# A change to a kernel

A Trainium2 kernel in Tile for eight cores. Each change is traced through the code before it is run; then its result is given, and at the end why.

## The inputs

From the reference program:

~~~python
D_MODEL = 1024
BATCH = 1
SEQ = 1024
DEPTH = 1
HEAD_DIM = 64
DSA_HEADS = 8
DIFF_HEADS = 4
DIFF_DIM = 64
IDX_HEADS = 8
IDX_DIM = 64
TOPK_MAX = 256
D_FF = 4 * D_MODEL
ROPE_THETA = 10000.0
EPS = 1e-6
Q_BLOCK = 128
NEG = -1e30
DSA_W = DSA_HEADS * HEAD_DIM
DIFF_W = DIFF_HEADS * 2 * DIFF_DIM
MIX_W = DSA_W + DIFF_W
IN_SIZES = (DSA_W, DSA_W, DSA_W,
            IDX_HEADS * IDX_DIM, IDX_DIM, IDX_HEADS,
            DIFF_W, DIFF_W, DIFF_W)
IN_COLS = int(sum(IN_SIZES))
SPLIT_POINTS = tuple(int(v) for v in np.cumsum(IN_SIZES)[:-1])
kernel_name = "hybrid_dsa_diffattn_sandwich_block"
f32 = jnp.float32
_drawn_inputs = setup_float32
def setup_float32(seed: int = 0) -> dict:
    key = jax.random.key(0)
    ks = jax.random.split(key, 16)
    nrm = jax.random.normal
    x = nrm(ks[0], (BATCH, SEQ, D_MODEL), f32)
    w_in = nrm(ks[1], (DEPTH, D_MODEL, IN_COLS), f32) * D_MODEL ** -0.5
    w_out = nrm(ks[2], (DEPTH, MIX_W, D_MODEL), f32) * MIX_W ** -0.5
    w_up = nrm(ks[3], (DEPTH, D_MODEL, D_FF), f32) * D_MODEL ** -0.5
    w_down = nrm(ks[4], (DEPTH, D_FF, D_MODEL), f32) * D_FF ** -0.5
    g_pre_mix = 1.0 + 0.02 * nrm(ks[5], (DEPTH, D_MODEL), f32)
    g_post_mix = 1.0 + 0.02 * nrm(ks[6], (DEPTH, D_MODEL), f32)
    g_pre_mlp = 1.0 + 0.02 * nrm(ks[7], (DEPTH, D_MODEL), f32)
    g_post_mlp = 1.0 + 0.02 * nrm(ks[8], (DEPTH, D_MODEL), f32)
    g_diff_sub = 1.0 + 0.02 * nrm(ks[9], (DEPTH, 2 * DIFF_DIM), f32)
    lambda_q1 = 0.1 * nrm(ks[10], (DEPTH, DIFF_DIM), f32)
    lambda_k1 = 0.1 * nrm(ks[11], (DEPTH, DIFF_DIM), f32)
    lambda_q2 = 0.1 * nrm(ks[12], (DEPTH, DIFF_DIM), f32)
    lambda_k2 = 0.1 * nrm(ks[13], (DEPTH, DIFF_DIM), f32)
    return {"x": x, "w_in": w_in, "w_out": w_out, "w_up": w_up, "w_down": w_down,
            "g_pre_mix": g_pre_mix, "g_post_mix": g_post_mix,
            "g_pre_mlp": g_pre_mlp, "g_post_mlp": g_post_mlp,
            "g_diff_sub": g_diff_sub,
            "lambda_q1": lambda_q1, "lambda_k1": lambda_k1,
            "lambda_q2": lambda_q2, "lambda_k2": lambda_k2}
def setup_float32(seed=0):
    import zlib
    import numpy as np
    out = dict(_drawn_inputs(seed))
    spreads = {}
    factors = {'g_post_mix': 3.651,
     'g_pre_mlp': 13.243,
     'g_post_mlp': 19.133,
     'g_diff_sub': 3.414,
     'lambda_q1': 8.0,
     'lambda_q2': 2.841}
    for name, (base, spread) in spreads.items():
        noise = np.random.default_rng([zlib.crc32(name.encode()), seed]).standard_normal(out[name].shape)
        drawn = base * np.exp(spread * noise) if base else spread * noise
        out[name] = __import__('jax').numpy.asarray(drawn.astype(out[name].dtype))
    for name, factor in factors.items():
        out[name] = (out[name] * factor).astype(out[name].dtype)
    return out
def setup_inputs():
    return {k: jnp.asarray(v).astype(jnp.bfloat16) for k, v in setup_float32(0).items()}
~~~

## The kernel

This version passes the check below. Parts that the changes do not touch are left out, as marked.

~~~python
import math
import ml_dtypes
import numpy as np
import concourse.bass as bass
import concourse.tile as tile
from concourse import mybir
BF = mybir.dt.bfloat16
F32 = mybir.dt.float32
F16 = mybir.dt.float16
ALU = mybir.AluOpType
ACTF = mybir.ActivationFunctionType
AX = mybir.AxisListType
S = 1024
D = 1024
OQA, OKA, OVA, OQI, OKI, OWI, OQD, OKD, OVD = 0, 512, 1024, 1536, 2048, 2112, 2120, 2632, 3144
TOPK = 256
NROUND = 13
SAFE = (60.0 * 8.0) ** 2
EPS = 1e-6
BIGM = 1e30
BIGC = 30000.0
GROUPS = [list(range(8))]
def input_shard_spec():
    return {}
def _consts():
    bf = ml_dtypes.bfloat16
    inv = 1.0 / (10000.0 ** (np.arange(0, 64, 2, dtype=np.float32) / 64))
    ang = np.arange(S, dtype=np.float32)[:, None] * inv[None, :]
    cos, sin = np.cos(ang), np.sin(ang)
    cs = np.stack([np.tile(cos, (1, 4)), np.tile(sin, (1, 4))], 1)
    csn = np.concatenate([cos, cos, -sin, sin], 1)
    rot = np.zeros((128, 128), np.float32)
    for b in range(2):
        for d in range(32):
            rot[64 * b + d, 64 * b + d + 32] = -1.0
            rot[64 * b + d + 32, 64 * b + d] = 1.0
    pos = np.arange(128)[None, :] * 8 + np.arange(8)[:, None]
    caus = np.where(np.arange(S)[None, None, :] <= pos[:, :, None], 0.0, -BIGC)
    cs_k = cs.reshape(8, 128, 2, 128).transpose(1, 0, 2, 3)
    cs_o = csn.reshape(128, 8, 128).transpose(1, 0, 2)
    idn = np.stack([np.eye(128), rot.T], 1)
    c = {"csk": cs_k, "cso": cs_o, "caus": caus, "idn": idn}
    return {k: np.ascontiguousarray(v).astype(bf) for k, v in c.items()}
def kernel(tc: tile.TileContext, ins: dict, outs: list) -> None:
    nc = tc.nc
    out = outs[0]
    C = {k: nc.inline_tensor(v, name=k + "_const") for k, v in _consts().items()}
    pid = nc.partition_id()
    x = ins["x"][0]
    w_in = ins["w_in"][0].rearrange("(k p) c -> p k c", p=128)
    w_out = ins["w_out"][0].rearrange("(k p) c -> p k c", p=128)
    w_up = ins["w_up"][0].rearrange("(k p) c -> p k c", p=128)
    w_down = ins["w_down"][0].rearrange("(k p) c -> p k c", p=128)
    ld = nc.sync.dma_start
    lda = nc.scalar.dma_start
    ldp = nc.gpsimd.dma_start
    V, A, P, G = nc.vector, nc.scalar, nc.tensor, nc.gpsimd
    from contextlib import ExitStack
    es = ExitStack()
    with es:
        cst = es.enter_context(tc.sbuf_pool(name="cst", bufs=1))
        big = es.enter_context(tc.sbuf_pool(name="big", bufs=1))
        ps = es.enter_context(tc.psum_pool(name="ps", bufs=1))
        KB = 1024
        def T(name, shape, dt, kb):
            return big.tile(shape, dt, name=name, offset=int(kb * KB))
        def psA(name, dt=F32, n=1024):
            return ps.tile([128, n], dt, name=name, tag="A", bufs=2)
        def after(inst, prev):
            tc.add_manual_dep(inst.ins, prev.ins.name, mybir.DependencyInfo(mybir.DependencyClass.NoSync, mybir.DependencyReason.DATA), reason="order")
        def psB(name, dt=F32, n=512):
            return ps.tile([128, n], dt, name=name, tag="B", bufs=4)
        idn = cst.tile([128, 2, 128], BF, name="idn")
        ld(out=idn[:], in_=C["idn"][:])
        ident, rotT = idn[:, 0, :], idn[:, 1, :]
        g2 = cst.tile([17, 128], BF, name="g2")
        lda(out=g2[0:8, :], in_=ins["g_pre_mix"][0].rearrange("(k p) -> k p", p=128))
        lda(out=g2[8:16, :], in_=ins["g_pre_mlp"][0].rearrange("(k p) -> k p", p=128))
        lda(out=g2[16:17, :], in_=ins["g_diff_sub"][0:1, :])
        xs = [T(f"x{t}", [128, D], BF, 2 * t) for t in range(8)]
        for t in range(8):
            ld(out=xs[t][:], in_=x[128 * t : 128 * t + 128, :])
        wkv = T("wkv", [128, 8, 256], BF, 42)
        for j, off in enumerate((OKA, OKD)):
            ld(out=wkv[:, :, 64 * j : 64 * j + 64], in_=w_in[:, :, bass.ds(pid * 64 + off, 64)])
        csk = T("csk", [128, 8, 2, 128], BF, 64)
        ld(out=csk[:], in_=C["csk"][:])
        widx = T("widx", [128, 8, 584], BF, 32)
        ld(out=widx[:], in_=w_in[:, :, OQI : OQI + 584])
        xo = cst.tile([128, D], BF, name="xo")
        ld(out=xo[:], in_=x.rearrange("(i r) d -> i r d", r=8)[:, bass.ds(pid, 1), :])
        cson = cst.tile([128, 128], BF, name="cson")
        ld(out=cson[:], in_=C["cso"][bass.ds(pid, 1), :, :])
        for j, off in enumerate((OVA, OVD)):
            ld(out=wkv[:, :, 128 + 64 * j : 192 + 64 * j], in_=w_in[:, :, bass.ds(pid * 64 + off, 64)])
        caus = cst.tile([128, S], BF, name="caus")
        ld(out=caus[:], in_=C["caus"][bass.ds(pid, 1), :, :])
        wqs = []
        for a, off in enumerate((OQA, OQD)):
            w = T(f"wq{a}", [128, 8, 512], BF, 112 + 8 * a)
            ld(out=w[:], in_=w_in[:, :, off : off + 512])
            wqs.append(w)
        ones = cst.tile([128, 128], BF, name="ones")
        V.memset(ones[:], 1.0)
        mhalf = cst.tile([128, 8], F32, name="mhalf")
        V.memset(mhalf[:], -0.5)
        def rsqrt(dst, ms):
            G.tensor_tensor(out=dst, in0=ms, in1=mhalf[:, 0 : ms.shape[-1]], op=ALU.pow)
        def rsqrt_eps(dst, ms):
            V.tensor_scalar(out=ms, in0=ms, scalar1=EPS, scalar2=None, op0=ALU.add)
            rsqrt(dst, ms)
        jks = []
        def mean_sq(dst, src, n, w=None):
            w = w or src.shape[-1]
            jk = T(f"junk{len(jks)}", [128, w], BF, 82)
            jks.append(jk)
            return A.activation(out=jk[:], in_=src, func=ACTF.Square, scale=float(n) ** -0.5, accum_out=dst)
        pe_order = ExitStack()
        pe_order.enter_context(tc.manual_schedule(engines={mybir.EngineType.PE}))
        def warm(n):
            pw_ = psB("warm")
            for _ in range(n):
                P.matmul(pw_[:], lhsT=ones[:], rhs=xo[:, 0:512], start=True, stop=True)
        pw0 = psB("warm0")
        for _ in range(44):
            P.matmul(pw0[:, 0:128], lhsT=ones[:], rhs=ones[:], start=True, stop=True)
        pg = psB("pg", BF)
        P.transpose(out=pg[:, 0:17], in_=g2[:], identity=ident[0:17, 0:17])
        gT = cst.tile([128, 17], F32, name="gT")
        V.tensor_copy(out=gT[:], in_=pg[:, 0:17])
        ssk = cst.tile([128, 8], F32, name="ssk")
        rk = cst.tile([128, 8], F32, name="rk")
        hT = T("hT", [128, 8, S], BF, 16)
        csr = T("csr", [128, 2, S], BF, 84)
        def xt(hf, ks):
            for k in ks:
                pt = psA("pt", BF, 512) if k % 4 == 3 else psB("pt", BF)
                for j in range(4):
                    P.transpose(out=pt[:, 128 * j : 128 * j + 128], in_=xs[4 * hf + j][:, 128 * k : 128 * k + 128], identity=ident)
                dst = hT[:, k, 512 * hf : 512 * hf + 512]
                V.tensor_scalar(out=dst, in0=pt[:], scalar1=gT[:, k : k + 1], scalar2=None, op0=ALU.mult)
        for hf in range(2):
            for j in range(4):
                mean_sq(ssk[:, 4 * hf + j : 4 * hf + j + 1], xs[4 * hf + j][:], D)
            rsqrt_eps(rk[:, 4 * hf : 4 * hf + 4], ssk[:, 4 * hf : 4 * hf + 4])
        csr_act = [None, None]
        def csr_half(hf):
            dr = T(f"dr{hf}", [128, 4, 128], BF, 92 + hf)
            for j in range(4):
                V.tensor_scalar(out=dr[:, j, :], in0=ident, scalar1=rk[:, 4 * hf + j : 4 * hf + j + 1], scalar2=None, op0=ALU.mult)
            pc = psA("pc")
            for a in range(2):
                for j in range(4):
                    P.matmul(pc[:, 512 * a + 128 * j : 512 * a + 128 * j + 128], lhsT=csk[:, 4 * hf + j, a, :], rhs=dr[:, j, :], start=True, stop=True)
            csr_act[hf] = A.activation(out=csr[:, :, 512 * hf : 512 * hf + 512], in_=pc[:].rearrange("p (a s) -> p a s", a=2), func=ACTF.Copy)
        rix = [0]
        def rope_t(dst, raw_ps, hf):
            i = rix[0] % 3
            rix[0] += 1
            raw = T(f"raw{rix[0]}", [128, 512], BF, 70.5 + 3 * i)
            t1 = T(f"rt1{rix[0]}", [128, 512], BF, 71.5 + 3 * i)
            t2 = T(f"rt2{rix[0]}", [128, 512], BF, 72.5 + 3 * i)
            sl = slice(512 * hf, 512 * hf + 512)
            A.activation(out=raw[:], in_=raw_ps, func=ACTF.Copy)
            def finish():
                rp = psB("rot")
                P.matmul(rp[:], lhsT=rotT, rhs=raw[:], start=True, stop=True)
                V.tensor_tensor(out=t1[:], in0=raw[:], in1=csr[:, 0, sl], op=ALU.mult)
                V.tensor_tensor(out=t2[:], in0=rp[:], in1=csr[:, 1, sl], op=ALU.mult)
                V.tensor_tensor(out=dst, in0=t1[:], in1=t2[:], op=ALU.add)
            return finish
        def gather(dst, src):
            with tc.collective(replica_groups=GROUPS, shared_outs=[dst[:]], sems=1) as cc:
                (recv,) = cc.sems
                inc = cc.remote_dma_broadcast_einops(dst[:], src[:], remote_sem=recv, repeat="R p f -> S p R f")
                cc.wait_inc(recv, inc, acquire=[dst[:]])
        VW = 1042
# ... lines 178 to 180 left out
        vm = T("vm", [128, VW], BF, 68)
        kiT = T("kiT", [128, S], BF, 80)
        wkd = T("wkd", [128, 8, 2, 64], BF, 46)
        def kproj(hf):
            pk = psB("pk")[:]
            for k in range(8):
                P.matmul(pk, lhsT=wkv[:, k, 0:128], rhs=hT[:, k, 512 * hf : 512 * hf + 512], start=(k == 0), stop=(k == 7))
            return rope_t(km[:, 512 * hf : 512 * hf + 512], pk, hf)
        def kiproj(hf):
            pk = psB("pki")[:]
            for k in range(8):
                P.matmul(pk, lhsT=wkd[:, k, :, :].rearrange("p a c -> p (a c)"), rhs=hT[:, k, 512 * hf : 512 * hf + 512], start=(k == 0), stop=(k == 7))
            return rope_t(kiT[:, 512 * hf : 512 * hf + 512], pk, hf)
        vmv = vm[:, 0:1040].rearrange("p (t a d) -> p t a d", t=8, a=2)
        G.memset(vm[:], 1.0)
        def vproj(t):
            for k in range(8):
                P.matmul(pvs[t][:, 128 * (t % 4) : 128 * (t % 4) + 128], lhsT=hT[:, k, 128 * t : 128 * t + 128], rhs=wkv[:, k, 128:256], start=(k == 0), stop=(k == 7))
        def vstore(t):
            A.activation(out=vmv[:, t, :, 0:64], in_=pvs[t][:, 128 * (t % 4) : 128 * (t % 4) + 128].rearrange("p (a d) -> p a d", a=2), func=ACTF.Copy, scale=rk[:, t : t + 1])
        xt(0, range(8))
        xt(1, range(5))
        fk0 = kproj(0)
        xt(1, range(5, 8))
        csr_half(0)
        fk1 = kproj(1)
        fk0()
        hTo = cst.tile([128, 8, 128], BF, name="hTo")
        for kk in range(2):
            pt = psB("pto", BF)
            for j in range(4):
                c = 512 * kk + 128 * j
                P.transpose(out=pt[:, 128 * j : 128 * j + 128], in_=xo[:, c : c + 128], identity=ident)
            V.tensor_tensor(
                out=hTo[:, 4 * kk : 4 * kk + 4, :],
                in0=pt[:].rearrange("p (j s) -> p j s", j=4),
                in1=gT[:, 4 * kk : 4 * kk + 4].unsqueeze(2).to_broadcast([128, 4, 128]),
                op=ALU.mult,
            )
        csr_half(1)
        fk1()
        gather(kvK, km)
        ksq = T("ksq", [128, S], BF, 53)
        A.activation(out=ksq[:], in_=km[:], func=ACTF.Square)
        sso = cst.tile([128, 1], F32, name="sso")
        after(mean_sq(sso[:], xo[:], D), csr_act[0])
        rso = cst.tile([128, 1], F32, name="rso")
        rsqrt_eps(rso[:], sso[:])
        dro = cst.tile([128, 128], BF, name="dro")
        G.tensor_scalar(out=dro[:], in0=ident, scalar1=rso[:], scalar2=None, op0=ALU.mult)
        def rope_n(dst, raw_ps, nm, kb, E=V):
            raw = T("rn" + nm, [128, 8, 64], BF, kb)
            t1 = T("rn1" + nm, [128, 8, 64], BF, kb + 1)
            t2 = T("rn2" + nm, [128, 8, 64], BF, kb + 2)
            A.activation(out=raw[:].rearrange("p h d -> p (h d)"), in_=raw_ps, func=ACTF.Copy, scale=rso[:])
            E.tensor_tensor(out=t1[:], in0=raw[:], in1=cson[:, 0:64].unsqueeze(1).to_broadcast([128, 8, 64]), op=ALU.mult)
            for b in range(2):
                E.tensor_tensor(
                    out=t2[:, :, 32 * b : 32 * b + 32],
                    in0=raw[:, :, 32 - 32 * b : 64 - 32 * b],
                    in1=cson[:, 64 + 32 * b : 96 + 32 * b].unsqueeze(1).to_broadcast([128, 8, 32]),
                    op=ALU.mult,
                )
            return E.tensor_tensor(out=dst, in0=t1[:], in1=t2[:], op=ALU.add)
        pq = psB("pqi")
        for k in range(8):
            P.matmul(pq[:], lhsT=hTo[:, k, :], rhs=widx[:, k, 0:512], start=(k == 0), stop=(k == 7))
        qin = T("qin", [128, 8, 64], BF, 55)
        rope_n(qin[:], pq[:], "i", 56)
        pw = psB("pw")
        for k in range(8):
            P.matmul(pw[:, 0:8], lhsT=hTo[:, k, :], rhs=widx[:, k, 576:584], start=(k == 0), stop=(k == 7))
        wix = cst.tile([128, 8], F32, name="wix")
        V.tensor_copy(out=wix[:], in_=pw[:, 0:8])
        dgw = cst.tile([128, 8, 128], BF, name="dgw")
        for h in range(8):
            if h < 4:
                A.activation(out=dgw[:, h, :], in_=ident, func=ACTF.Copy, scale=wix[:, h : h + 1])
            else:
                G.tensor_scalar(out=dgw[:, h, :], in0=ident, scalar1=wix[:, h : h + 1], scalar2=None, op0=ALU.mult)
        wkd_copy = G.tensor_copy(out=wkd[:], in_=widx[:, :, 512:576].unsqueeze(2).to_broadcast([128, 8, 2, 64]))
        fi0 = kiproj(0)
        pn = psA("pn")
        for n in range(2):
            P.matmul(pn[:, 512 * n : 512 * n + 512], lhsT=ones[:], rhs=ksq[:, 512 * n : 512 * n + 512], start=True, stop=True)
        V.tensor_reduce(out=vm[:, 1040:1041], in_=pn[:], axis=AX.X, op=ALU.max)
        fi1 = kiproj(1)
        fi0()
        qiT = cst.tile([128, 4, 128], BF, name="qiT")
        pt = psB("ptqi", BF)
        for m in range(4):
            P.transpose(out=pt[:, 128 * m : 128 * m + 128], in_=qin[:, 2 * m : 2 * m + 2, :].rearrange("p h d -> p (h d)"), identity=ident)
        V.tensor_copy(out=qiT[:].rearrange("p a b -> p (a b)"), in_=pt[:])
        qn = T("qn", [128, 8, 2, 64], BF, 76.5)
        def qproj(a):
            pq2 = psB("pq2")
            for k in range(8):
                P.matmul(pq2[:], lhsT=hTo[:, k, :], rhs=wqs[a][:, k, :], start=(k == 0), stop=(k == 7))
                if k == 3 and a == 0:
                    fi1()
            return rope_n(qn[:, :, a, :], pq2[:], f"q{a}", 73.5 - 3 * a, V if a == 0 else G)
        qproj(0)
        pvs = {}
        pvs[0] = pvs[1] = psA("pv")
        psc = psA("psc")
        def logits(m):
            pls = [[psB("pl") for _ in range(2)] for _ in range(2)]
            rl = [[T(f"rl{m}_{n}_{b}", [128, 512], BF, 88 + 4 * (m % 2) + 2 * n + b) for b in range(2)] for n in range(2)]
            for n in range(2):
                for b in range(2):
                    P.matmul(pls[n][b][:], lhsT=qiT[64 * b : 64 * b + 64, m, :], rhs=kiT[64 * b : 64 * b + 64, 512 * n : 512 * n + 512], start=True, stop=True)
            for n in range(2):
                A.activation(out=rl[n][0][:], in_=pls[n][0][:], func=ACTF.Relu)
                V.tensor_scalar(out=rl[n][1][:], in0=pls[n][1][:], scalar1=0.0, scalar2=None, op0=ALU.max)
            return rl
        def weigh(m, rl):
            for n in range(2):
                for b in range(2):
                    P.matmul(psc[:, 512 * n : 512 * n + 512], lhsT=dgw[:, 2 * m + b, :], rhs=rl[n][b][:], start=(m == 0 and b == 0), stop=(m == 3 and b == 1))
        rls = [logits(0)]
        vproj(0)
        vproj(1)
        for m in range(4):
            if m < 3:
                rls.append(logits(m + 1))
            weigh(m, rls[m])
        for t in range(2):
            vstore(t)
        q1_done = qproj(1)
        for tt in range(2, 8, 2):
            pvs[tt] = pvs[tt + 1] = psB("pvb")
            for t in (tt, tt + 1):
                vproj(t)
            for t in (tt, tt + 1):
                vstore(t)
        gather(kvV, vm)
        qT = cst.tile([128, 8, 128], BF, name="qT")
        pt = psB("ptq", BF, 1024)
        for r in range(8):
            P.transpose(out=pt[:, 128 * r : 128 * r + 128], in_=qn[:, r, :, :].rearrange("p a d -> p (a d)"), identity=ident)
        A.activation(out=qT[:].rearrange("p a b -> p (a b)"), in_=pt[:], func=ACTF.Copy)
        amax = cst.tile([128, 1], F32, name="amax")
        V.tensor_reduce(out=amax[:], in_=psc[:], axis=AX.X, op=ALU.max, apply_absolute_value=True)
        bnd = cst.tile([128, 1], F32, name="bnd")
        V.tensor_scalar(out=bnd[:], in0=amax[:], scalar1=1.001, scalar2=1e-20, op0=ALU.mult, op1=ALU.add)
        ibnd = cst.tile([128, 1], F32, name="ibnd")
        V.reciprocal(out=ibnd[:], in_=bnd[:])
        sc = T("sc", [128, S], F16, 0)
        sc_inst = V.scalar_tensor_tensor(out=sc[:], in0=psc[:], scalar=ibnd[:], in1=caus[:], op0=ALU.mult, op1=ALU.add)
        dumpd = T("dumpd", [128, S], BF, 4)
        step = [2.003 / 2.0 ** (i + 1) for i in range(NROUND)]
        th = cst.tile([128, 1], F32, name="th", bufs=3)
        V.memset(th[:], -1.0 + step[0])
        def sm(name):
            return cst.tile([128, 1], F32, name=name, bufs=3)
        t_round = []
        for i in range(NROUND):
            last = i == NROUND - 1
            cd, qs, tn = sm("cd"), sm("qs"), sm("th")
            V.tensor_scalar(out=dumpd[:], in0=sc[:], scalar1=th[:], scalar2=None, op0=ALU.is_ge, op1=ALU.add, accum_out=cd[:])
            V.tensor_scalar(out=qs[:], in0=cd[:], scalar1=TOPK - 0.5, scalar2=step[i], op0=ALU.is_ge, op1=ALU.mult)
            t_round.append(V.tensor_scalar(out=tn[:], in0=th[:], scalar1=qs[:], scalar2=step[i] if last else step[i + 1], op0=ALU.add, op1=ALU.subtract))
            th = tn
        lo, hi = th, sm("hi")
        V.tensor_scalar(out=hi[:], in0=lo[:], scalar1=step[-1], scalar2=None, op0=ALU.add)
        def late(inst):
            after(inst, wkd_copy)
        lmb = cst.tile([128, 4, 64], BF, name="lmb")
        for j, n in enumerate(("lambda_q1", "lambda_k1", "lambda_q2", "lambda_k2")):
            late(ldp(out=lmb[:, j, :], in_=ins[n][0:1, :].to_broadcast([128, 64])))
        gpm = cst.tile([128, D], BF, name="gpm")
        late(ldp(out=gpm[:], in_=ins["g_post_mix"][0:1, :].to_broadcast([128, D])))
        gpl = cst.tile([128, D], BF, name="gpl")
        late(ldp(out=gpl[:], in_=ins["g_post_mlp"][0:1, :].to_broadcast([128, D])))
        lpr = cst.tile([128, 2, 64], F32, name="lpr")
        G.tensor_tensor(out=lpr[:], in0=lmb[:, 0:4:2, :], in1=lmb[:, 1:4:2, :], op=ALU.mult)
        def later(inst):
            after(inst, sc_inst)
            return inst
        rob = cst.tile([128, 1], BF, name="rob")
        later(V.tensor_copy(out=rob[:], in_=rso[:]))
        rinv = cst.tile([128, 1], F32, name="rinv")
        V.reciprocal(out=rinv[:], in_=rob[:])
        lsm = cst.tile([128, 2], F32, name="lsm")
        later(V.tensor_reduce(out=lsm[:], in_=lpr[:], axis=AX.X, op=ALU.add))
        lex = cst.tile([128, 2], F32, name="lex")
        A.activation(out=lex[:], in_=lsm[:], func=ACTF.Exp)
        lam = cst.tile([128, 1], F32, name="lam")
        lam_init = 0.8 - 0.6 * math.exp(0.0)
        V.scalar_tensor_tensor(out=lam[:], in0=lex[:, 0:1], scalar=lam_init, in1=lex[:, 1:2], op0=ALU.add, op1=ALU.subtract)
        gs8 = cst.tile([128, 1], F32, name="gs8")
        G.tensor_scalar(out=gs8[:], in0=gT[:, 16:17], scalar1=1.0 - lam_init, scalar2=None, op0=ALU.mult)
        qsq = T("qsq", [128, 16, 64], BF, 82)
        qn3 = qn[:].rearrange("p r a d -> p (r a) d")
        G.tensor_tensor(out=qsq[:], in0=qn3, in1=qn3, op=ALU.mult)
        qss = T("qss", [128, 16, 32], F32, 94)
        G.tensor_tensor(out=qss[:], in0=qsq[:, :, 0:32], in1=qsq[:, :, 32:64], op=ALU.add)
        w = 16
        while w:
            qss_done = G.tensor_tensor(out=qss[:, :, 0:w], in0=qss[:, :, 0:w], in1=qss[:, :, w : 2 * w], op=ALU.add)
            w //= 2
        mix = cst.tile([128, D], BF, name="mix")
        PTs = T("PT", [128, 2, 8, 2, 4, 128], BF, 96)
        PT = [PTs[:, g] for g in range(2)]
        for g in range(2):
            for kb in range(1, 8):
                after(G.memset(PT[g][:, kb, :, :, 0 : 16 * kb], 0.0), q1_done if g == 0 else qss_done)
        def combine(g, os):
            ri = cst.tile([128, 2, 2], F32, name="ri", bufs=2)
            ri2 = cst.tile([128, 2], F32, name="ri2", bufs=2)
            dt2 = cst.tile([128, 2, 2, 64], F32, name="dt2", bufs=2)
            od = cst.tile([128, 2, 2, 64], F32, name="od", bufs=2)
            for h, o in enumerate(os):
                V.reciprocal(out=ri[:, h, :], in_=o[:, :, 0, 64])
                V.tensor_tensor(out=ri2[:, h : h + 1], in0=ri[:, h, 1:2], in1=lam[:], op=ALU.mult)
                A.activation(out=dt2[:, h, :, :], in_=o[:, 1, :, 0:64], func=ACTF.Copy, scale=ri2[:, h : h + 1])
                V.scalar_tensor_tensor(out=od[:, h, :, :], in0=o[:, 0, :, 0:64], scalar=ri[:, h, 0:1], in1=dt2[:, h, :, :], op0=ALU.mult, op1=ALU.subtract)
            ss = cst.tile([128, 2], F32, name="dss", bufs=2)
            djk = cst.tile([128, 128], BF, name="djk")
            for h in range(2):
                A.activation(out=djk[:], in_=od[:, h, :, :].rearrange("p a d -> p (a d)"), func=ACTF.Square, scale=128.0**-0.5, accum_out=ss[:, h : h + 1])
            rs = cst.tile([128, 2], F32, name="drs", bufs=2)
            rsqrt_eps(rs[:], ss[:])
            for h in range(2):
                c = 512 + 256 * g + 128 * h
                V.tensor_scalar(out=mix[:, c : c + 128], in0=od[:, h, :, :].rearrange("p a d -> p (a d)"), scalar1=rs[:, h : h + 1], scalar2=None, op0=ALU.mult)
        def pv_diff(g):
            accs = [psB("accd") for _ in range(2)]
            for j in range(4):
                h0 = 2 * ((4 * g + j) // 2)
# ... lines 411 to 421 left out
            combs[g] = [a[:, 0:260].rearrange("p (c a d) -> p c a d", c=2, a=2) for a in accs]
        combs = [None, None]
        def scores(g, kb):
            q0 = 16 * kb
            n = 128 - q0
            st = psA("st")
            sv = st[:].rearrange("p (a z) -> p a z", a=2)[:, :, 0 : 4 * n].rearrange("p a (j n) -> p a j n", j=4)
            for j in range(4):
                r = 4 * g + j
                for a in range(2):
                    P.matmul(sv[:, a, j, :], lhsT=kvK[64 * a : 64 * a + 64, r, 128 * kb : 128 * kb + 128], rhs=qT[64 * a : 64 * a + 64, r, q0:128], start=(a == 0 or j == 0), stop=(a == 0))
            P.matmul(sv[:, 1, :, 0:16], lhsT=caus[:, 128 * kb : 128 * kb + 128], rhs=ident[:, q0 : q0 + 16].unsqueeze(1).to_broadcast([128, 4, 16]), start=False, stop=True)
            A.activation(out=PT[g][:, kb, :, :, q0:128], in_=sv, func=ACTF.Exp, scale=0.125)
        for kb in range(8):
            scores(0, kb)
            warm(2 if kb < 4 else 1)
        qmx = cst.tile([128, 1], BF, name="qmx")
        after(V.tensor_reduce(out=qmx[:], in_=qss[:, :, 0], axis=AX.X, op=ALU.max), t_round[9])
        pqm = psB("pqm", BF)
        P.transpose(out=pqm[0:1, 0:128], in_=qmx[:], identity=ident)
        qn2 = cst.tile([1, 1], F32, name="qn2")
        V.tensor_reduce(out=qn2[:], in_=pqm[0:1, 0:128], axis=AX.X, op=ALU.max)
        pvd = pv_diff(0)
        for kb in range(8):
            scores(1, kb)
            next(pvd)
        next(pvd, None)
        cs = sm("cs")
        gt = T("gt", [128, S], BF, 10)
        V.tensor_scalar(out=gt[:], in0=sc[:], scalar1=hi[:], scalar2=None, op0=ALU.is_ge, op1=ALU.add, accum_out=cs[:])
        ge = T("ge", [128, S], BF, 8)
        V.tensor_scalar(out=ge[:], in0=sc[:], scalar1=lo[:], scalar2=None, op0=ALU.is_ge)
        room = sm("room")
        V.tensor_scalar(out=room[:], in0=cs[:], scalar1=-1.0, scalar2=TOPK + 0.5, op0=ALU.mult, op1=ALU.add)
        cum = T("cum", [128, S], F16, 12)
        se = T("se", [128, S], BF, 2)
        sel = T("sel", [128, S], BF, 6)
        selT = T("selT", [128, 8, 128], BF, 92)
        for n in range(2):
            sl = slice(512 * n, 512 * n + 512)
            V.tensor_tensor_scan(out=cum[:, sl], data0=ge[:, sl], data1=gt[:, sl], initial=0.0 if n == 0 else cum[:, 511:512], op0=ALU.add, op1=ALU.subtract)
            V.scalar_tensor_tensor(out=se[:, sl], in0=cum[:, sl], scalar=room[:], in1=ge[:, sl], op0=ALU.is_le, op1=ALU.mult)
            V.tensor_tensor(out=sel[:, sl], in0=se[:, sl], in1=gt[:, sl], op=ALU.max)
            ptm = psB("ptm", BF)
            for j in range(4):
                c = 512 * n + 128 * j
                P.transpose(out=ptm[:, 128 * j : 128 * j + 128], in_=sel[:, c : c + 128], identity=ident)
            V.tensor_copy(out=selT[:, 4 * n : 4 * n + 4, :], in_=ptm[:].rearrange("p (j s) -> p j s", j=4))
        def masks(g):
            for kb in range(8):
                q0 = 16 * kb
                pa = PT[g][:, kb, 0, :, q0:128]
                V.tensor_tensor(out=pa, in0=pa, in1=selT[:, kb, q0:128].unsqueeze(1).to_broadcast([128, 4, 128 - q0]), op=ALU.mult)
        def dsa_norm(g, av):
            ra = cst.tile([128, 4], F32, name="ra", bufs=2)
            V.reciprocal(out=ra[:], in_=av[:, :, 64])
            V.tensor_tensor(out=mix[:, 256 * g : 256 * g + 256].rearrange("p (j d) -> p j d", j=4), in0=av[:, :, 0:64], in1=ra[:].unsqueeze(2).to_broadcast([128, 4, 64]), op=ALU.mult)
        def pv_dsa(g):
            acc = psB("acca")
            for kb in range(8):
                for j in range(4):
                    r = 4 * g + j
                    P.matmul(acc[:, 65 * j : 65 * j + 65], lhsT=PT[g][:, kb, 0, j, :], rhs=kvV[:, r, 130 * kb : 130 * kb + 65], start=(kb == 0 and j == 0), stop=(kb == 7 and j == 3))
            return acc[:, 0:260].rearrange("p (j d) -> p j d", j=4)
        combine(0, combs[0])
        for _ in pv_diff(1):
# ... lines 488 to 492 left out
        kn2 = cst.tile([1, 1], F32, name="kn2")
        V.tensor_reduce(out=kn2[:], in_=kvV[0:1, :, 1040], axis=AX.X, op=ALU.max)
        flag = cst.tile([1, 1], mybir.dt.int32, name="flag")
        V.tensor_scalar(out=flag[:], in0=qn2[:], scalar1=kn2[:], scalar2=SAFE, op0=ALU.mult, op1=ALU.is_le)
# ... lines 497 to 500 left out
        with tc.If(fv < 1):
# ... lines 502 to 513 left out
            with tc.For_i(0, 2, 1) as a:
                with tc.For_i(0, 8, 1) as r:
# ... lines 516 to 518 left out
                    mx = cst.tile([128, 1], F32, name="mx")
# ... lines 520 to 565 left out
        mixT = cst.tile([128, 8, 128], BF, name="mixT")
# ... lines 567 to 577 left out
        yss = cst.tile([128, 2], F32, name="yss")
# ... lines 579 to 585 left out
        yms = cst.tile([128, 1], F32, name="yms")
        V.tensor_scalar(out=yms[:], in0=yss[:, 0:1], scalar1=yss[:, 1:2], scalar2=EPS, op0=ALU.add, op1=ALU.add)
        yrs = cst.tile([128, 1], F32, name="yrs")
# ... lines 589 to 594 left out
        a1T = cst.tile([128, 8, 128], BF, name="a1T")
# ... lines 596 to 620 left out
        after(V.scalar_tensor_tensor(out=x1[:], in0=y[:], scalar=yrs[:], in1=gpm[:], op0=ALU.mult, op1=ALU.mult), a1_lastv)
        V.tensor_tensor(out=x1[:], in0=x1[:], in1=xo[:], op=ALU.add)
        ss1 = cst.tile([128, 1], F32, name="ss1")
        jk1 = T("jk1", [128, D], BF, 140)
        jk1_act = A.activation(out=jk1[:], in_=x1[:], func=ACTF.Square, scale=float(D) ** -0.5, accum_out=ss1[:])
        r1 = cst.tile([128, 1], F32, name="r1")
        rsqrt_eps(r1[:], ss1[:])
        rho = cst.tile([128, 1], F32, name="rho")
        V.tensor_tensor(out=rho[:], in0=r1[:], in1=rinv[:], op=ALU.mult)
        irho = cst.tile([128, 1], F32, name="irho")
        V.reciprocal(out=irho[:], in_=rho[:])
        irho2 = cst.tile([128, 1], F32, name="irho2")
        V.tensor_tensor(out=irho2[:], in0=irho[:], in1=irho[:], op=ALU.mult)
        zeps = cst.tile([128, 1], F32, name="zeps")
        V.scalar_tensor_tensor(out=zeps[:], in0=irho2[:], scalar=EPS, in1=irho2[:], op0=ALU.mult, op1=ALU.mult)
        y2 = psA("y2")
        zss = cst.tile([128, 2], F32, name="zss")
# ... lines 638 to 644 left out
        zms = cst.tile([128, 1], F32, name="zms")
        V.tensor_scalar(out=zms[:], in0=zss[:, 0:1], scalar1=zss[:, 1:2], scalar2=zeps[:], op0=ALU.add, op1=ALU.add)
        zrs = cst.tile([128, 1], F32, name="zrs")
# ... lines 648 to 658 left out
~~~

## The check

Each version is built for the chip and then run in the instruction-level simulator with its race detector on. The run must end, and the outputs must be finite and agree with the reference within bounds. A version can fail by a data race, a semaphore race, a deadlock, NaN or inf, wrong values, a read of memory that it has not written, or a refusal by the build. The simulator fills memory that was never written with NaN and refuses most reads of bytes that still belong to an earlier tile. Tile gives a tile its slot at its first write; tiles of one tag take their slots in the order in which the code first writes them, while other ready work may be reordered; a deadlock over slots is found when the kernel is built.

## Change 1, to the kernel above

~~~diff
--- before.py
+++ after.py
@@ -68,8 +68,12 @@
             return ps.tile([128, n], dt, name=name, tag="A", bufs=2)
         def after(inst, prev):
             tc.add_manual_dep(inst.ins, prev.ins.name, mybir.DependencyInfo(mybir.DependencyClass.NoSync, mybir.DependencyReason.DATA), reason="order")
-        def psB(name, dt=F32, n=512):
-            return ps.tile([128, n], dt, name=name, tag="B", bufs=4)
+        ring = [[0, 1, 2, 3], 0]
+        def psB(name, dt=F32, n=512, slot=None):
+            if slot is None:
+                slot = ring[0][ring[1] % len(ring[0])]
+                ring[1] += 1
+            return ps.tile([128, n], dt, name=name, tag=f"B{slot}", bufs=1)
         idn = cst.tile([128, 2, 128], BF, name="idn")
         ld(out=idn[:], in_=C["idn"][:])
         ident, rotT = idn[:, 0, :], idn[:, 1, :]
@@ -83,18 +87,20 @@
         wkv = T("wkv", [128, 8, 256], BF, 42)
         for j, off in enumerate((OKA, OKD)):
             ld(out=wkv[:, :, 64 * j : 64 * j + 64], in_=w_in[:, :, bass.ds(pid * 64 + off, 64)])
+        xo = cst.tile([128, D], BF, name="xo")
+        ld(out=xo[:], in_=x.rearrange("(i r) d -> i r d", r=8)[:, bass.ds(pid, 1), :])
         csk = T("csk", [128, 8, 2, 128], BF, 64)
         ld(out=csk[:], in_=C["csk"][:])
         widx = T("widx", [128, 8, 584], BF, 32)
         ld(out=widx[:], in_=w_in[:, :, OQI : OQI + 584])
-        xo = cst.tile([128, D], BF, name="xo")
-        ld(out=xo[:], in_=x.rearrange("(i r) d -> i r d", r=8)[:, bass.ds(pid, 1), :])
         cson = cst.tile([128, 128], BF, name="cson")
         ld(out=cson[:], in_=C["cso"][bass.ds(pid, 1), :, :])
         for j, off in enumerate((OVA, OVD)):
             ld(out=wkv[:, :, 128 + 64 * j : 192 + 64 * j], in_=w_in[:, :, bass.ds(pid * 64 + off, 64)])
         caus = cst.tile([128, S], BF, name="caus")
         ld(out=caus[:], in_=C["caus"][bass.ds(pid, 1), :, :])
+        cauz = cst.tile([128, S], BF, name="cauz")
+        V.tensor_scalar(out=cauz[:], in0=caus[:], scalar1=0.5 * BIGC, scalar2=2 * BIGM / BIGC, op0=ALU.add, op1=ALU.mult)
         wqs = []
         for a, off in enumerate((OQA, OQD)):
             w = T(f"wq{a}", [128, 8, 512], BF, 112 + 8 * a)
@@ -102,6 +108,9 @@
             wqs.append(w)
         ones = cst.tile([128, 128], BF, name="ones")
         V.memset(ones[:], 1.0)
+        hlv = cst.tile([128, NROUND], F32, name="hlv")
+        for i in range(NROUND):
+            V.memset(hlv[:, i : i + 1], 2.003 / 2.0 ** (i + 1))
         mhalf = cst.tile([128, 8], F32, name="mhalf")
         V.memset(mhalf[:], -0.5)
         def rsqrt(dst, ms):
@@ -117,8 +126,8 @@
             return A.activation(out=jk[:], in_=src, func=ACTF.Square, scale=float(n) ** -0.5, accum_out=dst)
         pe_order = ExitStack()
         pe_order.enter_context(tc.manual_schedule(engines={mybir.EngineType.PE}))
-        def warm(n):
-            pw_ = psB("warm")
+        def warm(n, slot=None):
+            pw_ = psB("warm", slot=slot)
             for _ in range(n):
                 P.matmul(pw_[:], lhsT=ones[:], rhs=xo[:, 0:512], start=True, stop=True)
         pw0 = psB("warm0")
@@ -141,7 +150,7 @@
                 V.tensor_scalar(out=dst, in0=pt[:], scalar1=gT[:, k : k + 1], scalar2=None, op0=ALU.mult)
         for hf in range(2):
             for j in range(4):
-                mean_sq(ssk[:, 4 * hf + j : 4 * hf + j + 1], xs[4 * hf + j][:], D)
+                sq_last = mean_sq(ssk[:, 4 * hf + j : 4 * hf + j + 1], xs[4 * hf + j][:], D)
             rsqrt_eps(rk[:, 4 * hf : 4 * hf + 4], ssk[:, 4 * hf : 4 * hf + 4])
         csr_act = [None, None]
         def csr_half(hf):
@@ -154,6 +163,7 @@
                     P.matmul(pc[:, 512 * a + 128 * j : 512 * a + 128 * j + 128], lhsT=csk[:, 4 * hf + j, a, :], rhs=dr[:, j, :], start=True, stop=True)
             csr_act[hf] = A.activation(out=csr[:, :, 512 * hf : 512 * hf + 512], in_=pc[:].rearrange("p (a s) -> p a s", a=2), func=ACTF.Copy)
         rix = [0]
+        raws = []
         def rope_t(dst, raw_ps, hf):
             i = rix[0] % 3
             rix[0] += 1
@@ -161,7 +171,9 @@
             t1 = T(f"rt1{rix[0]}", [128, 512], BF, 71.5 + 3 * i)
             t2 = T(f"rt2{rix[0]}", [128, 512], BF, 72.5 + 3 * i)
             sl = slice(512 * hf, 512 * hf + 512)
-            A.activation(out=raw[:], in_=raw_ps, func=ACTF.Copy)
+            raw_act = A.activation(out=raw[:], in_=raw_ps, func=ACTF.Copy)
+            after(raw_act, sq_last)
+            raws.append(raw_act)
             def finish():
                 rp = psB("rot")
                 P.matmul(rp[:], lhsT=rotT, rhs=raw[:], start=True, stop=True)
@@ -186,10 +198,13 @@
             for k in range(8):
                 P.matmul(pk, lhsT=wkv[:, k, 0:128], rhs=hT[:, k, 512 * hf : 512 * hf + 512], start=(k == 0), stop=(k == 7))
             return rope_t(km[:, 512 * hf : 512 * hf + 512], pk, hf)
-        def kiproj(hf):
+        def kiproj(hf, mid=()):
             pk = psB("pki")[:]
             for k in range(8):
                 P.matmul(pk, lhsT=wkd[:, k, :, :].rearrange("p a c -> p (a c)"), rhs=hT[:, k, 512 * hf : 512 * hf + 512], start=(k == 0), stop=(k == 7))
+                if k == 3:
+                    for f in mid:
+                        f()
             return rope_t(kiT[:, 512 * hf : 512 * hf + 512], pk, hf)
         vmv = vm[:, 0:1040].rearrange("p (t a d) -> p t a d", t=8, a=2)
         G.memset(vm[:], 1.0)
@@ -203,8 +218,6 @@
         fk0 = kproj(0)
         xt(1, range(5, 8))
         csr_half(0)
-        fk1 = kproj(1)
-        fk0()
         hTo = cst.tile([128, 8, 128], BF, name="hTo")
         for kk in range(2):
             pt = psB("pto", BF)
@@ -217,8 +230,17 @@
                 in1=gT[:, 4 * kk : 4 * kk + 4].unsqueeze(2).to_broadcast([128, 4, 128]),
                 op=ALU.mult,
             )
+        fk1 = kproj(1)
+        fk0()
         csr_half(1)
-        fk1()
+        pq = psB("pqi")
+        for k in range(8):
+            P.matmul(pq[:], lhsT=hTo[:, k, :], rhs=widx[:, k, 0:512], start=(k == 0), stop=(k == 7))
+            if k == 3:
+                fk1()
+        pw = psB("pw")
+        for k in range(8):
+            P.matmul(pw[:, 0:8], lhsT=hTo[:, k, :], rhs=widx[:, k, 576:584], start=(k == 0), stop=(k == 7))
         gather(kvK, km)
         ksq = T("ksq", [128, S], BF, 53)
         A.activation(out=ksq[:], in_=km[:], func=ACTF.Square)
@@ -242,35 +264,29 @@
                     op=ALU.mult,
                 )
             return E.tensor_tensor(out=dst, in0=t1[:], in1=t2[:], op=ALU.add)
-        pq = psB("pqi")
-        for k in range(8):
-            P.matmul(pq[:], lhsT=hTo[:, k, :], rhs=widx[:, k, 0:512], start=(k == 0), stop=(k == 7))
         qin = T("qin", [128, 8, 64], BF, 55)
         rope_n(qin[:], pq[:], "i", 56)
-        pw = psB("pw")
-        for k in range(8):
-            P.matmul(pw[:, 0:8], lhsT=hTo[:, k, :], rhs=widx[:, k, 576:584], start=(k == 0), stop=(k == 7))
         wix = cst.tile([128, 8], F32, name="wix")
         V.tensor_copy(out=wix[:], in_=pw[:, 0:8])
-        dgw = cst.tile([128, 8, 128], BF, name="dgw")
-        for h in range(8):
-            if h < 4:
-                A.activation(out=dgw[:, h, :], in_=ident, func=ACTF.Copy, scale=wix[:, h : h + 1])
-            else:
-                G.tensor_scalar(out=dgw[:, h, :], in0=ident, scalar1=wix[:, h : h + 1], scalar2=None, op0=ALU.mult)
         wkd_copy = G.tensor_copy(out=wkd[:], in_=widx[:, :, 512:576].unsqueeze(2).to_broadcast([128, 8, 2, 64]))
         fi0 = kiproj(0)
         pn = psA("pn")
         for n in range(2):
             P.matmul(pn[:, 512 * n : 512 * n + 512], lhsT=ones[:], rhs=ksq[:, 512 * n : 512 * n + 512], start=True, stop=True)
         V.tensor_reduce(out=vm[:, 1040:1041], in_=pn[:], axis=AX.X, op=ALU.max)
-        fi1 = kiproj(1)
-        fi0()
         qiT = cst.tile([128, 4, 128], BF, name="qiT")
-        pt = psB("ptqi", BF)
-        for m in range(4):
-            P.transpose(out=pt[:, 128 * m : 128 * m + 128], in_=qin[:, 2 * m : 2 * m + 2, :].rearrange("p h d -> p (h d)"), identity=ident)
-        V.tensor_copy(out=qiT[:].rearrange("p a b -> p (a b)"), in_=pt[:])
+        def qi_t():
+            pt = psB("ptqi", BF)
+            for m in range(4):
+                P.transpose(out=pt[:, 128 * m : 128 * m + 128], in_=qin[:, 2 * m : 2 * m + 2, :].rearrange("p h d -> p (h d)"), identity=ident)
+            V.tensor_copy(out=qiT[:].rearrange("p a b -> p (a b)"), in_=pt[:])
+        fi1 = kiproj(1, (qi_t, fi0))
+        dgw = cst.tile([128, 8, 128], BF, name="dgw")
+        for h in range(8):
+            if h < 4:
+                after(A.activation(out=dgw[:, h, :], in_=ident, func=ACTF.Copy, scale=wix[:, h : h + 1]), raws[2])
+            else:
+                G.tensor_scalar(out=dgw[:, h, :], in0=ident, scalar1=wix[:, h : h + 1], scalar2=None, op0=ALU.mult)
         qn = T("qn", [128, 8, 2, 64], BF, 76.5)
         def qproj(a):
             pq2 = psB("pq2")
@@ -281,29 +297,41 @@
             return rope_n(qn[:, :, a, :], pq2[:], f"q{a}", 73.5 - 3 * a, V if a == 0 else G)
         qproj(0)
         pvs = {}
-        pvs[0] = pvs[1] = psA("pv")
-        psc = psA("psc")
-        def logits(m):
-            pls = [[psB("pl") for _ in range(2)] for _ in range(2)]
-            rl = [[T(f"rl{m}_{n}_{b}", [128, 512], BF, 88 + 4 * (m % 2) + 2 * n + b) for b in range(2)] for n in range(2)]
-            for n in range(2):
-                for b in range(2):
-                    P.matmul(pls[n][b][:], lhsT=qiT[64 * b : 64 * b + 64, m, :], rhs=kiT[64 * b : 64 * b + 64, 512 * n : 512 * n + 512], start=True, stop=True)
-            for n in range(2):
-                A.activation(out=rl[n][0][:], in_=pls[n][0][:], func=ACTF.Relu)
-                V.tensor_scalar(out=rl[n][1][:], in0=pls[n][1][:], scalar1=0.0, scalar2=None, op0=ALU.max)
+        ring[0] = [0, 1]
+        pscs = [psB("psc", slot=2 + n) for n in range(2)]
+        units = [(m, n) for n in range(2) for m in range(4)]
+        def logits(i):
+            m, n = units[i]
+            pl = psA("pl")
+            rl = [T(f"rl{m}_{n}_{b}", [128, 512], BF, 88 + 2 * (i % 3) + b) for b in range(2)]
+            for b in range(2):
+                P.matmul(pl[:, 512 * b : 512 * b + 512], lhsT=qiT[64 * b : 64 * b + 64, m, :], rhs=kiT[64 * b : 64 * b + 64, 512 * n : 512 * n + 512], start=True, stop=True)
+            A.activation(out=rl[0][:], in_=pl[:, 0:512], func=ACTF.Relu)
+            V.tensor_scalar(out=rl[1][:], in0=pl[:, 512:1024], scalar1=0.0, scalar2=None, op0=ALU.max)
             return rl
-        def weigh(m, rl):
-            for n in range(2):
-                for b in range(2):
-                    P.matmul(psc[:, 512 * n : 512 * n + 512], lhsT=dgw[:, 2 * m + b, :], rhs=rl[n][b][:], start=(m == 0 and b == 0), stop=(m == 3 and b == 1))
-        rls = [logits(0)]
-        vproj(0)
-        vproj(1)
-        for m in range(4):
-            if m < 3:
-                rls.append(logits(m + 1))
-            weigh(m, rls[m])
+        def weigh(i, rl):
+            m, n = units[i]
+            for b in range(2):
+                P.matmul(pscs[n][:], lhsT=dgw[:, 2 * m + b, :], rhs=rl[b][:], start=(m == 0 and b == 0), stop=(m == 3 and b == 1))
+        sc = T("sc", [128, S], F32, 0)
+        amx = cst.tile([128, 2], F32, name="amx")
+        def peak(n):
+            V.tensor_reduce(out=amx[:, n : n + 1], in_=pscs[n][:], axis=AX.X, op=ALU.max, apply_absolute_value=True)
+        def scored(n):
+            return V.tensor_tensor(out=sc[:, 512 * n : 512 * n + 512], in0=pscs[n][:], in1=cauz[:, 512 * n : 512 * n + 512], op=ALU.min)
+        rls = [logits(0), logits(1)]
+        for i in range(8):
+            weigh(i, rls[i])
+            if i < 6:
+                rls.append(logits(i + 2))
+            if i == 3:
+                peak(0)
+                scored(0)
+            if i == 0:
+                pvs[0] = pvs[1] = psB("pvb")
+                vproj(0)
+                vproj(1)
+        ring[0] = [0, 1, 2, 3]
         for t in range(2):
             vstore(t)
         q1_done = qproj(1)
@@ -319,30 +347,26 @@
         for r in range(8):
             P.transpose(out=pt[:, 128 * r : 128 * r + 128], in_=qn[:, r, :, :].rearrange("p a d -> p (a d)"), identity=ident)
         A.activation(out=qT[:].rearrange("p a b -> p (a b)"), in_=pt[:], func=ACTF.Copy)
+        peak(1)
         amax = cst.tile([128, 1], F32, name="amax")
-        V.tensor_reduce(out=amax[:], in_=psc[:], axis=AX.X, op=ALU.max, apply_absolute_value=True)
-        bnd = cst.tile([128, 1], F32, name="bnd")
-        V.tensor_scalar(out=bnd[:], in0=amax[:], scalar1=1.001, scalar2=1e-20, op0=ALU.mult, op1=ALU.add)
-        ibnd = cst.tile([128, 1], F32, name="ibnd")
-        V.reciprocal(out=ibnd[:], in_=bnd[:])
-        sc = T("sc", [128, S], F16, 0)
-        sc_inst = V.scalar_tensor_tensor(out=sc[:], in0=psc[:], scalar=ibnd[:], in1=caus[:], op0=ALU.mult, op1=ALU.add)
+        V.tensor_scalar(out=amax[:], in0=amx[:, 0:1], scalar1=amx[:, 1:2], scalar2=1e-20, op0=ALU.max, op1=ALU.max)
+        stp = cst.tile([128, NROUND], F32, name="stp")
+        V.tensor_scalar(out=stp[:], in0=hlv[:], scalar1=amax[:], scalar2=None, op0=ALU.mult)
+        th = cst.tile([128, 1], F32, name="th", bufs=3)
+        V.tensor_scalar(out=th[:], in0=amax[:], scalar1=-1.001, scalar2=stp[:, 0:1], op0=ALU.mult, op1=ALU.add)
+        sc_inst = scored(1)
         dumpd = T("dumpd", [128, S], BF, 4)
-        step = [2.003 / 2.0 ** (i + 1) for i in range(NROUND)]
-        th = cst.tile([128, 1], F32, name="th", bufs=3)
-        V.memset(th[:], -1.0 + step[0])
         def sm(name):
             return cst.tile([128, 1], F32, name=name, bufs=3)
         t_round = []
         for i in range(NROUND):
-            last = i == NROUND - 1
             cd, qs, tn = sm("cd"), sm("qs"), sm("th")
             V.tensor_scalar(out=dumpd[:], in0=sc[:], scalar1=th[:], scalar2=None, op0=ALU.is_ge, op1=ALU.add, accum_out=cd[:])
-            V.tensor_scalar(out=qs[:], in0=cd[:], scalar1=TOPK - 0.5, scalar2=step[i], op0=ALU.is_ge, op1=ALU.mult)
-            t_round.append(V.tensor_scalar(out=tn[:], in0=th[:], scalar1=qs[:], scalar2=step[i] if last else step[i + 1], op0=ALU.add, op1=ALU.subtract))
+            V.tensor_scalar(out=qs[:], in0=cd[:], scalar1=TOPK - 0.5, scalar2=stp[:, i : i + 1], op0=ALU.is_ge, op1=ALU.mult)
+            t_round.append(V.tensor_scalar(out=tn[:], in0=th[:], scalar1=qs[:], scalar2=stp[:, min(i + 1, NROUND - 1) : min(i + 1, NROUND - 1) + 1], op0=ALU.add, op1=ALU.subtract))
             th = tn
         lo, hi = th, sm("hi")
-        V.tensor_scalar(out=hi[:], in0=lo[:], scalar1=step[-1], scalar2=None, op0=ALU.add)
+        V.tensor_scalar(out=hi[:], in0=lo[:], scalar1=stp[:, NROUND - 1 : NROUND], scalar2=None, op0=ALU.add)
         def late(inst):
             after(inst, wkd_copy)
         lmb = cst.tile([128, 4, 64], BF, name="lmb")
~~~

### Trace

1. The hunks in order.
- `psB`: one tag `"B"` with `bufs=4` becomes four tags `B0`..`B3` with `bufs=1`, chosen by the counter `ring`.
- The load of `xo` moves up; `cauz` (2 KiB bf16) is added; `hlv` (13 F32) is added.
- `warm` gains `slot`; `sq_last` is recorded; each `raw_act` is ordered after it; `raws` collects them.
- `kiproj` takes callbacks `mid` at k = 3.
- `hTo` moves before `kproj(1)`; `pqi` and `pw` move before `gather(kvK, km)`, with `fk1` inside `pqi`.
- `ptqi` becomes `qi_t`, called with `fi0` inside `kiproj(1)`; `dgw` moves below it.
- Logits: eight units, `pl` on tag A, `pscs` on B2 and B3, `rl` at 88..94 KiB, `pvs[0]` on tag B.
- `sc` is F32 at 0..4 KiB, unnormalised; `amx`, `amax`, `stp` and `th` replace `bnd`, `ibnd` and `step`.

2. PSUM space. Tag A holds 2 × 4 KiB = 4 banks; B0..B3 hold one bank each: 8 banks in all. The widest printed psB tile is `psB("ptq", BF, 1024)`, 2048 bytes, one bank. It fits.

3. Is any fixed slot wanted while its holder waits on a later PE instruction? PE keeps code order, so this is the deadlock to look for. Counting calls: `pw0` 0, `pg` 1; `xt(0)` takes 2..7 (k = 3, 7 use tag A); `xt(1, range(5))` takes 8..11; `pk` 12 (slot 0); k = 5, 6 take 13, 14; `pto` 15, 16 (slots 3, 0). Slot 0 at 16 waits for `raw_act` of `kproj(0)`, already issued. `kproj(1)` is 17 (slot 1), `rot` of `fk0` 18 (slot 2).
Then `pqi` 19 (slot 3, holder `pto` 15, read by V) and `rot` of `fk1` 20 (slot 0, holder `pto` 16, read by V). `pw` 21 (slot 1) waits for the raw copy of `kproj(1)`. `pki` 22 (slot 2) waits for V's `t2` of `fk0`, which needs `csr` half 0, written from matmuls placed earlier.

4. Continuing: `pki` of `kiproj(1)` is 23 (slot 3). Its holder `pqi` is read by ACT with `scale=rso[:]`; `rso` comes from `sso`, ordered only after `csr_act[0]`, so it needs no later matmul. `ptqi` 24 (slot 0) follows `rot` 20; `rot` of `fi0` 25 (slot 1) follows `pw`, read by `wix`. `pq2` 26 (slot 2) follows `pki` 22; `rot` of `fi1` 27 (slot 3) follows `pki` 23. `pscs` on 2 and 3 then follow `pq2` and that `rot`, both with readers already issued. `pvb` is 28, 28 % 2 = 0, holder `ptqi`. No cycle to this point.

5. After `ring[0] = [0, 1, 2, 3]`: `qproj(1)` is 29 (slot 1); `pvb` for tt = 2 is 30 (slot 2, holder `pscs[0]`, read by `peak(0)` and `scored(0)` in the loop). For tt = 4 it is 31, slot 3, whose holder `pscs[1]` is read by `peak(1)` and `scored(1)`, both written further down the code. Does `vproj(4)` wait for ever? Those two need `weigh(7)`, `cauz` and space at 0..4 KiB; none needs `vproj(4)` or anything after it. V is not under `manual_schedule`, and V has no work between `scored(0)` and `peak(1)` that needs `vproj(4)`: `vstore` is on ACT, `qproj(1)` ropes on G. V releases the bank and PE only stalls.

6. The rest of the ring: `pvb` 32 (slot 0, read by `vstore`), `ptq` 33 (slot 1), eight warms 34..41 without readers, `pqm` 42 (slot 2), `accd` 43, 44 (slots 3, 0), `ptm` 45, 46 (slots 1, 2; `pqm` is read by `qn2`). The `accd` pair of `pv_diff(1)` takes 47, 48, slots 3 and 0, after `combine(0, combs[0])`, which reads the old pair on V and ACT. The body of `pv_diff` and the parts around the `tc.If` are left out, so later counts are not established; the printed readers of these accumulators wait on no later matmul.

7. Rope scratch: raw numbers 1..4 use i = 0, 1, 2, 0. Does raw 4 at 70.5 overwrite raw 1 early? `fk0` finishes before `kiproj(1)`. `qn` at 76.5..78.5 overlaps raw 3, used up by `fi0` inside `kiproj(1)`, before `qproj(0)`. The q0 scratch at 73.5 overlaps raw 2, used up by `fk1`. The q1 scratch at 70.5 overlaps raw 4, used up by `fi1` in `qproj(0)`. Each reader is traced before the new writer.

8. Order edges. `raw_act` after `sq_last`: the squares need only x loads and scratch at 82, so no cycle. `raws[2]` is the copy of `kiproj(0)` and exists when `dgw` is traced (four entries by then); it needs `wkd`, not `dgw`. `hTo` is written before `pqi` reads it. `km` is complete (`fk0`, `fk1`) before `gather(kvK, km)`.

9. Logits. Units run (0,0), (1,0), (2,0), (3,0), (0,1)..(3,1). `rl` slots are i % 3: `logits(3)` reuses 88..90 after `weigh(0)`, traced at i = 1 after `weigh(1)`; the last, `logits(7)`, uses 90..92 after `weigh(4)`. `dr0` and `dr1` at 92, 93 were consumed by `csr_half`. `pl` has two slots, and `logits(2)` waits for the Relu and max of unit 0. ACT reads columns 0:512 and V 512:1024: separate banks. The two row tiles b = 0, 1 write separate banks, as the Trainium skill's PSUM page demands of different row tiles.
Accumulation: `start=(m == 0 and b == 0)` opens `pscs[n]` once, and each bank holds one group. `vproj(1)` starting in the bank of `vproj(0)` clears bits, not data, of a finished group, by the same page.

10. `sc` grows to 0..4 KiB, and `se` sits at 2..4. Is `sc` read after `se` is written? `gt` and `ge` are the last printed reads, both before the loop that writes `se`; inside it only `cum`, `ge`, `gt`, `room` are read. `dumpd` starts at 4. The earlier owners `x0` and `x1` end with `xt` and `mean_sq`. That overlap closes on the order of `ge` before `se`.

11. Values. bf16 rounds -30000 to -29952, so `cauz` is (0 + 15000) × 6.667e25 = 1e30 for allowed keys and about -9.97e29 for masked ones; `min` keeps a score or puts -9.97e29. All finite in bf16 and F32. With a = `amax`, `th` starts at -1.001a + 1.0015a = 0.0005a. If every round fails, the subtractions s1 + ... + s12 + s12 equal s0, so `lo` = -1.001a, below every causal score and above masked ones: short rows keep all their keys. If every round passes, `hi` = 1.002a, above a. A middle round adds s_i - s_{i+1}, or subtracts s_{i+1}, as before, scaled by a. The last index is min(13, 12) = 12, inside `stp`. The final bracket is 2.003a/8192, and `room` settles ties as before; F32 scores are finer than F16.

12. Operands: `scored` and `peak` have one PSUM input each; pointer scalars in `tn` are both F32, so they have the same dtype, as the Trainium skill's VectorE page requires of two [P, 1] scalars. `hlv` has all 13 columns set before `stp` reads them; `amx` has both columns before `amax`; `cauz` comes from a loaded `caus`. SBUF grows by about 2 KiB in `cst`; the total cannot be formed.

13. Weighing: no printed line gives a fault. The riskiest access is `vproj(4)` taking B3 from `pscs[1]`, closed by `peak(1)` and `scored(1)` needing nothing after `weigh(7)`. The remaining doubt is a fixed ring slot in the left-out code around the `tc.If`. The forecast is that the version passes.

Verdict before the run: it passes the check (chance of passing: 77 in 100).

### Result

The version passed the check.

## Why change 1 passed

A near version read memory that it had not written, or went out of bounds:

~~~text
concourse.bass_interp.WorkerFailure: Worker process crashed during simulation: 1 (exit code 1), 3 (exit code 1)
Worker 1 raised RuntimeError: Attempt to read data for sbuf tensor amx_550 (id: 79) accessed memory that's uninitialized
(The other workers' errors are in this exception's `raised`, and on stderr.)
~~~

From that version to this one:

~~~diff
--- before.py
+++ after.py
@@ -316,6 +316,7 @@
         sc = T("sc", [128, S], F32, 0)
         amx = cst.tile([128, 2], F32, name="amx")
+        def peak(n):
+            V.tensor_reduce(out=amx[:, n : n + 1], in_=pscs[n][:], axis=AX.X, op=ALU.max, apply_absolute_value=True)
         def scored(n):
-            V.tensor_reduce(out=amx[:, n : n + 1], in_=pscs[n][:], axis=AX.X, op=ALU.max, apply_absolute_value=True)
             return V.tensor_tensor(out=sc[:, 512 * n : 512 * n + 512], in0=pscs[n][:], in1=cauz[:, 512 * n : 512 * n + 512], op=ALU.min)
         rls = [logits(0), logits(1)]
@@ -325,4 +326,5 @@
                 rls.append(logits(i + 2))
             if i == 3:
+                peak(0)
                 scored(0)
             if i == 0:
@@ -346,4 +348,5 @@
             P.transpose(out=pt[:, 128 * r : 128 * r + 128], in_=qn[:, r, :, :].rearrange("p a d -> p (a d)"), identity=ident)
         A.activation(out=qT[:].rearrange("p a b -> p (a b)"), in_=pt[:], func=ACTF.Copy)
+        peak(1)
         amax = cst.tile([128, 1], F32, name="amax")
         V.tensor_scalar(out=amax[:], in0=amx[:, 0:1], scalar1=amx[:, 1:2], scalar2=1e-20, op0=ALU.max, op1=ALU.max)
~~~

A place that breaks easily is the split of the two-bank score tile into two tiles of one bank each. Its peak is now built by two writes into `amx`, and `amax` reads both columns: `in0=amx[:, 0:1], scalar1=amx[:, 1:2]`. Each column needs its `V.tensor_reduce` written earlier in the code than that read. `peak(0)` stands in the loop at `i == 3`, after `weigh(3)` closes the first group. `peak(1)` stands directly before `amax`, after `weigh(7)`.

In the near version the reduce sat inside `scored(n)`. `sc_inst = scored(1)` comes after `amax`, `stp` and `th`, so column 1 was first written after its reader. The message, "Attempt to read data for sbuf tensor amx_550 ... uninitialized", names that tensor. That column 1 is the missing part follows from the code, since `scored(0)` had already written column 0.

The deciding rule, that unwritten memory may as a rule not be read, comes from the check and the message. That Tile takes the dependency from the order in which the code is traced comes from its description, so a write that comes later in the code cannot feed the read.

The bank ring also holds in the printed part: `vproj(4)` takes B3 from `pscs[1]`, and `peak(1)` and `scored(1)` wait on no matmul after `weigh(7)`.

On a chip. No chip run of this version is shown, and a pass in the simulator leaves that open.

The trace in hindsight. The forecast was right. Step 12 decided it with "`amx` has both columns before `amax`", but it asserted this without quoting `peak(1)`. Step 13 ranked the bank handover at `vproj(4)` as riskiest instead, and the near run shows that the order of the writes to `amx` is a place where a near version fails; nothing shown compares the two margins. No step's conclusion proves false. Step 10 is wrong in one detail: inside the loop that writes `se`, `se` and `sel` are read too; its point, that `sc` is not read there, stands. The recount gives the same values: `pvb` at 28 with slot 0, `qproj(1)` at 29, `ptq` at 33, `pqm` at 42; -30000 rounds to -29952; `lo` ends at -1.001a when every round fails. Steps 6 and 13 left open the ring slots in and after `pv_diff` and around the `tc.If`, because those lines are left out. The pass settles that they build without a deadlock over slots and that the SBUF total fits; whether the arm under `tc.If(fv < 1)` ran is not shown.

To carry over. When a reduction is split into per-half writes and the consumer of all halves is moved or reordered, check in code order that every column's write comes before the first read of that column.
